# A change to a kernel

A Trainium2 kernel in Tile. Each change is traced through the code before it is run; then its result is given, and at the end why.

## The inputs

From the reference program:

~~~python
D_MODEL = 1024
BATCH = 1
SEQ = 256
DEPTH = 4
N_MIXERS = 3
D_FF = 2816
EPS = 1e-6
D_RNN = D_MODEL
RG_BLOCK = 128
RG_NBLOCKS = D_RNN // RG_BLOCK
RG_CONV = 4
RG_C = 8.0
FOX_HEADS = 16
FOX_HEAD_DIM = D_MODEL // FOX_HEADS
Q_BLOCK = 128
CV_KERNEL = 31
kernel_name = 'hybrid_rglru_fox_conformer_macaron'
~~~

The reference program's inputs, by name, type and shape:

~~~text
x: float32 [1, 256, 1024]
ffn_norm: float32 [4, 2, 1024]
ffn_w_in: float32 [4, 2, 1024, 5632]
ffn_w_out: float32 [4, 2, 2816, 1024]
mix_norm: float32 [4, 1024]
rg_w_in: float32 [2, 1024, 2048]
rg_conv_w: float32 [2, 4, 1024]
rg_conv_b: float32 [2, 1024]
rg_w_a: float32 [2, 8, 128, 128]
rg_b_a: float32 [2, 1024]
rg_w_x: float32 [2, 8, 128, 128]
rg_b_x: float32 [2, 1024]
rg_lambda: float32 [2, 1024]
rg_w_out: float32 [2, 1024, 1024]
fox_w_in: float32 [1, 1024, 3088]
fox_b_f: float32 [1, 16]
fox_q_norm: float32 [1, 64]
fox_k_norm: float32 [1, 64]
fox_w_out: float32 [1, 1024, 1024]
cv_w_in: float32 [1, 1024, 2048]
cv_b_in: float32 [1, 2048]
cv_dw_w: float32 [1, 31, 1024]
cv_dw_b: float32 [1, 1024]
cv_ln_g: float32 [1, 1024]
cv_ln_b: float32 [1, 1024]
cv_w_out: float32 [1, 1024, 1024]
cv_b_out: float32 [1, 1024]
~~~

## The kernel

This version passes the check below. Parts that the changes do not touch are left out, as marked.

~~~python
import numpy as np
import concourse.bass as bass
import concourse.tile as tile
from concourse import bacc as _bacc
from concourse import mybir
from concourse.bass_utils import run_bass_kernel_spmd as _run
from concourse.masks import make_identity
F32 = mybir.dt.float32
F32R = mybir.dt.float32r
I32 = mybir.dt.int32
AF = mybir.ActivationFunctionType
ALU = mybir.AluOpType
AX = mybir.AxisListType.X
PSUM = bass.MemoryType.PSUM
P = 128
D = 1024
KD = D // P
T = 256
TT = T // P
DEPTH = 4
FF = 2816
NF = FF // P
EPS = 1e-6
HEADS = 16
HD = 64
FPAD = 32
CK = 31
RK = 4
PADC = T + CK - 1
PADR = T + RK - 1
NEG = -1.0e30
SHARED = 3
CV_IN = (6, 7)
DVE_TAPS = [(0, 0, CK), (2, 0, CK), (5, 0, CK), (3, 15, 25)]
POOL_TAPS = [(1, 0, CK), (3, 0, 15), (4, 0, CK)]
PE_TAPS = [(3, 25, CK), (6, 0, CK), (7, 0, CK)]
MIXERS = [(i % 3, i // 3) for i in range(DEPTH)]
VEC = {}
_off = 0
for _name, _n in (
    [("norm%d" % i, KD) for i in range(3 * DEPTH)]
    + [("rcw%d" % s, RK * KD) for s in range(2)]
    + [("rcb%d" % s, KD) for s in range(2)]
    + [("rba%d" % s, KD) for s in range(2)]
    + [("rbx%d" % s, KD) for s in range(2)]
    + [("lam", 2 * KD), ("qg", 1), ("kg", 1), ("cbin", 2 * KD), ("cdw", CK * KD),
       ("cdb", KD), ("clg", KD), ("clb", KD), ("cbo", KD), ("bf", HEADS)]
):
    VEC[_name] = (_off, _n)
    _off += _n
NVEC = _off
N_IN = DEPTH * 2 * NF + 2 * 8 + 12 + 8
N_OUT = DEPTH * 2 * NF + DEPTH * KD
class Feed:
    def __init__(self, nc, src, n, width, pool, raw_bufs, part_bufs, tag):
        self.nc, self.src, self.n, self.width = nc, src, n, width
        self.pool, self.raw_bufs, self.part_bufs, self.tag = pool, raw_bufs, part_bufs, tag
        self.raw, self.parts, self.plan, self.pieces = {}, {}, {}, {}
        self.nd = self.ns = self.nu = 0
    def load(self, upto):
        while self.nd < min(upto, self.n):
            t = self.pool.tile([P, self.width], F32, tag=self.tag + "r", bufs=self.raw_bufs,
                               name=f"{self.tag}r{self.nd}")
            for c in self.cuts(self.nd):
                self.nc.sync.dma_start(t[:, c], self.src[self.nd][:, c])
            self.raw[self.nd] = t
            self.nd += 1
    def cuts(self, i):
        n = self.pieces.get(i, 1)
        w = self.width // n
        return [slice(j * w, (j + 1) * w) for j in range(n)]
    def split_steps(self):
        nc, i = self.nc, self.ns
        self.load(i + 1)
        raw = self.raw.pop(i)
        hi, lo = (self.pool.tile([P, self.width], F32R, tag=self.tag + x, bufs=self.part_bufs,
                                 name=f"{self.tag}{x}{i}") for x in "hl")
        self.parts[i] = (hi, lo)
        self.ns += 1
        cast, rest = self.plan.get(i, ("act", "dve"))
        rest = nc.gpsimd if rest == "pool" else nc.vector
        for c in self.cuts(i):
            if cast == "act":
                nc.scalar.activation(hi[:, c], raw[:, c], AF.Copy)
            else:
                nc.vector.tensor_copy(hi[:, c], raw[:, c])
            rest.tensor_tensor(lo[:, c], raw[:, c], hi[:, c].bitcast(F32), op=ALU.subtract)
            yield
    def split(self, upto):
        while self.ns < min(upto, self.n):
            for _ in self.split_steps():
                pass
    def take(self):
        self.split(self.nu + 1)
        r = self.parts.pop(self.nu)
        self.nu += 1
        return r
    def ahead(self, depth):
        self.split(self.nu + depth)
        self.load(self.ns + self.raw_bufs)
class Trunk:
    def __init__(self, nc, tc, ap, nsub):
        self.nc, self.tc, self.ap, self.nsub = nc, tc, ap, nsub
    def build(self, pools):
        nc = self.nc
        self.const, self.wpool, self.work, self.slab, self.psum = pools
        c = self.const
        self.fin = Feed(nc, self.ap["win"], N_IN, 2 * D, self.wpool, 2, 3, "wi")
        self.fout = Feed(nc, self.ap["wout"], N_OUT, D, self.wpool, 3, 3, "wo")
        self.x = [c.tile([P, 2, T], F32, name=f"x{b}") for b in range(4)]
        self.vec = c.tile([P, NVEC], F32, name="vec")
        nc.sync.dma_start(self.x[0], self.ap["xT"][:, 0:2, :])
        nc.sync.dma_start(self.vec, self.ap["vec"])
        self.fin.pieces[0] = 4
        self.fin.load(1)
        for b in range(1, 4):
            nc.sync.dma_start(self.x[b], self.ap["xT"][:, 2 * b:2 * b + 2, :])
        self.fin.load(2)
        self.fout.load(2)
        self.ident = c.tile([P, P], F32, name="ident")
        make_identity(nc, self.ident)
        self.ones = c.tile([P, P], F32, name="ones")
        nc.gpsimd.memset(self.ones, 1.0)
        self.seq = 0
        self.fin.plan[0] = ("dve", "dve")
        self.fin.pieces[1] = 2
        first = self.fin.split_steps()
        for b in range(4):
            self.prep_hi(b, 0, False)
            next(first)
            self.prep_sq(b, 0, True)
            self.prep_lo(b, 0)
        for _ in first:
            pass
        self.fin.split(2)
        for s in range(self.nsub):
            l, part = divmod(s, 3)
            last = s == self.nsub - 1
            for i in (2, 3) if s else (3,):
                self.fin.plan[self.fin.nu + i] = ("act", "pool")
            if part != 1:
                hook = None
                if s == 0:
                    hook = self.setup_lambda()
                elif s + 1 < self.nsub and part == 0 and MIXERS[l][0] == 2:
                    hook = self.conv_setup()
                self.ffn(s, last, hook, 1 if s == 0 else 6)
            else:
                kind, slot = MIXERS[l]
                (self.rg, self.fox, self.conv)[kind](s, slot, last)
    def v(self, name, i=None):
        o, n = VEC[name]
        if i is None:
            return self.vec[:, o:o + n]
        return self.vec[:, o + i:o + i + 1]
    def prep_hi(self, b, s, sq=True):
        nc = self.nc
        if b == 0:
            self.xh, self.xl = ([self.work.tile([P, 2, T], F32R, tag=f"x{p}{i}", bufs=1,
                                                name=f"x{p}{s}_{i}") for i in range(4)]
                                for p in "hl")
            self.acc = self.work.tile([P, 2, T], F32, tag="acc", bufs=1, name=f"acc{s}")
        for j in range(2):
            nc.scalar.activation(self.xh[b][:, j], self.x[b][:, j], AF.Copy,
                                 scale=self.v(f"norm{s}", 2 * b + j))
        if sq:
            self.prep_sq(b, s)
    def prep_sq(self, b, s, pool=False):
        nc = self.nc
        sq = self.acc
        if b:
            sq = self.work.tile([P, 2, T], F32, tag="sq", bufs=2, name=f"sq{s}_{b}")
        if pool:
            nc.gpsimd.tensor_tensor(sq, self.x[b], self.x[b], op=ALU.mult)
        else:
            nc.scalar.activation(sq, self.x[b], AF.Square)
        if b:
            nc.gpsimd.tensor_tensor(self.acc, self.acc, sq, op=ALU.add)
    def prep_lo(self, b, s):
        for j in range(2):
            self.nc.vector.scalar_tensor_tensor(self.xl[b][:, j], self.x[b][:, j],
                                                self.v(f"norm{s}", 2 * b + j),
                                                self.xh[b][:, j].bitcast(F32),
                                                op0=ALU.mult, op1=ALU.subtract)
    def pr(self, shape=None):
        self.seq += 1
        return self.psum.tile(shape or [P, 2, T], F32, tag="pr", bufs=3, name=f"pr{self.seq}")
    def st(self, shape):
        self.seq += 1
        return self.psum.tile(shape, F32, tag="st", bufs=1, name=f"st{self.seq}")
    def tmp(self, shape, tag, bufs=1, dt=F32):
        self.seq += 1
        return self.work.tile(shape, dt, tag=tag, bufs=bufs, name=f"{tag}_{self.seq}")
    def rsqrt(self, z, shape, tag, iters=3):
        nc = self.nc
        y = self.tmp(shape, tag + "y")
        t = self.tmp([P, T], "sg", 2)[:, :shape[1]]
        nc.vector.tensor_scalar(y.bitcast(I32), z.bitcast(I32), -0.5, 1597463007.0,
                                op0=ALU.mult, op1=ALU.add)
        for _ in range(iters):
            nc.vector.tensor_tensor(t, z, y, op=ALU.mult)
            nc.vector.scalar_tensor_tensor(t, t, -0.5, y, op0=ALU.mult, op1=ALU.mult)
            nc.vector.scalar_tensor_tensor(y, t, 1.5, y, op0=ALU.add, op1=ALU.mult)
        return y
    def norm_stat(self):
        nc = self.nc
        ps = self.st([P, T])
        for j in range(2):
            nc.tensor.matmul(ps, self.ones, self.acc[:, j], start=(j == 0), stop=(j == 1))
        z = self.tmp([P, T], "h", 2)
        nc.vector.tensor_scalar(z, ps, 1.0 / D, EPS, op0=ALU.mult, op1=ALU.add)
        self.r_b = self.rsqrt(z, [P, T], "r")
    def norm_start(self):
        self.fin.ahead(2)
        self.norm_stat()
    def bcast_cols(self, ps, cols):
        for i, col in enumerate(cols):
            self.nc.tensor.transpose(ps[:, i * P:(i + 1) * P], col.to_broadcast([P, P]), self.ident)
    def rb(self, n):
        return self.r_b[:, None, :].to_broadcast([P, n, T])
    def xk(self, k):
        return self.xh[k // 2][:, k % 2], self.xl[k // 2][:, k % 2]
    def in_steps(self, ps, ahead=2):
        nc = self.nc
        hi, lo = self.fin.take()
# ... lines 226 to 235 left out
        self.fin.ahead(ahead)
    def in_unit(self, hook=None, at=2, ahead=2):
        ps = self.pr()
        for k, _ in enumerate(self.in_steps(ps, ahead)):
            if hook and k + 1 == at:
                hook()
        return ps
    def bank(self, b):
        self.seq += 1
        return self.psum.tile([P, 2, T], F32, tag=f"o{b}", bufs=1, name=f"o{b}_{self.seq}")
    def open_out(self):
        self.o = [self.bank(b) for b in range(4)]
    def out_mm(self, m, w, y, first, last):
        hi, lo = w
        yh, yl = y
        for i, (wt, mv) in enumerate(((hi, yh), (hi, yl), (lo, yh))):
            self.nc.tensor.matmul(self.o[m // 2][:, m % 2], wt[:, m * P:(m + 1) * P], mv,
                                  start=(first and m % 2 == 0 and i == 0), stop=(last and i == 2),
                                  skip_group_check=True)
    def out_steps(self, y, first, ahead=True):
        w = self.fout.take()
        for m in range(KD):
            self.out_mm(m, w, y, first, False)
            yield
        if ahead:
            self.fout.ahead(2)
    def out_unit(self, y, first, ahead=True):
        for _ in self.out_steps(y, first, ahead):
            pass
    def out_tail(self, ys, s, last, coef, bias=None):
        nc = self.nc
        ws = [self.fout.take() for _ in ys]
        for b in range(4):
            for i, y in enumerate(ys):
                for j in range(2):
                    self.out_mm(2 * b + j, ws[i], y, False, i == len(ys) - 1)
            if bias is None:
                nc.vector.scalar_tensor_tensor(self.x[b], self.o[b], coef, self.x[b],
                                               op0=ALU.mult, op1=ALU.add)
            else:
                for j in range(2):
                    nc.vector.scalar_tensor_tensor(self.x[b][:, j], self.o[b][:, j],
                                                   self.v(bias, 2 * b + j), self.x[b][:, j],
                                                   op0=ALU.add, op1=ALU.add)
            if last:
                nc.sync.dma_start(self.ap["out"][:, 2 * b:2 * b + 2, :], self.x[b])
            else:
                self.prep_hi(b, s + 1)
                if b:
                    self.prep_lo(b - 1, s + 1)
        if not last:
            self.prep_lo(3, s + 1)
    def y_pair(self):
        self.seq += 1
        return (self.work.tile([P, T], F32R, tag="yh", bufs=4, name=f"yh{self.seq}"),
                self.work.tile([P, T], F32R, tag="yl", bufs=4, name=f"yl{self.seq}"))
    def ffn(self, s, last, hook=None, pace=0):
        nc = self.nc
        ps, ys = {}, {}
        def evac(p):
            gu = self.tmp([P, 2, T], "gu", 2)
            nc.vector.tensor_tensor(gu, ps.pop(p), self.rb(2), op=ALU.mult)
            sg = self.tmp([P, T], "sg", 2)
            nc.scalar.activation(sg, gu[:, 0], AF.Silu)
            h = self.tmp([P, T], "h", 2)
            nc.vector.tensor_tensor(h, sg, gu[:, 1], op=ALU.mult)
            yh, yl = ys[p] = self.y_pair()
            nc.scalar.activation(yh, h, AF.Copy)
            nc.vector.tensor_tensor(yl, h, yh.bitcast(F32), op=ALU.subtract)
        lag = 3
        for p in range(NF):
            ps[p] = self.in_unit(self.norm_start if p == 1 else None, 5 if s == 0 else 1)
            if p == 1:
                evac(0)
                evac(1)
                self.fout.ahead(2)
            elif p > 1:
                if p == lag:
                    self.open_out()
                if p >= lag:
                    self.out_unit(ys.pop(p - lag), p == lag)
                evac(p)
            if p > 3 and hook:
                for _ in range(pace):
                    next(hook, None)
        for k in range(NF - lag, NF - 2):
            self.out_unit(ys.pop(k), False)
        self.out_tail([ys.pop(NF - 2), ys.pop(NF - 1)], s, last, 0.5)
    def log_sigmoid(self, z, n):
        nc = self.nc
        a, k, f, e, q, w = (self.tmp([P, TT * HEADS], "ls" + i)[:, :n] for i in "akfeqw")
        ki = self.tmp([P, TT * HEADS], "lsi", dt=I32)[:, :n]
        nc.vector.scalar_tensor_tensor(a, z, -1.0, z, op0=ALU.mult, op1=ALU.max)
        nc.vector.tensor_scalar(a, a, 86.0, None, op0=ALU.min)
# ... lines 330 to 334 left out
        yield
        nc.scalar.activation(f, f, AF.Tanh, scale=0.5)
        yield
        nc.vector.tensor_scalar(e, f, 1.0, None, op0=ALU.add)
# ... lines 339 to 356 left out
    def setup_lambda(self):
        nc = self.nc
        z = self.const.tile([P, 2 * KD], F32, name="lsl")
        nc.vector.tensor_copy(z, self.v("lam"))
        yield from self.log_sigmoid(z, 2 * KD)
        self.c2 = self.const.tile([P, 2 * KD], F32, name="c2")
        self.c4 = self.const.tile([P, 2 * KD], F32, name="c4")
# ... lines 364 to 366 left out
        for s in range(2):
            for nm, lst in (("rba", self.hba), ("rbx", self.hbx)):
                t = self.const.tile([P, KD], F32, name=f"h{nm}{s}")
                nc.vector.tensor_scalar(t, self.v(f"{nm}{s}"), 0.5, None, op0=ALU.mult)
                lst.append(t)
    def slabs(self, n):
        self.seq += 1
        return [self.slab.tile([P, KD * PADC], F32, tag=f"s{i}", bufs=1, name=f"s{i}_{self.seq}")
                for i in range(n)]
    def rg(self, s, slot, last):
        nc = self.nc
        S = self.slabs(6)
        wg = S[3][:, :2 * KD * P].rearrange("p (g n c) -> p g n c", g=2, n=KD)
        nc.sync.dma_start(wg, self.ap["wg"][slot])
        up = S[0][:, :KD * PADR].rearrange("p (n t) -> p n t", n=KD)
        v8 = lambda t: t[:, :KD * T].rearrange("p (n t) -> p n t", n=KD)
        uc, tr, ti, ee, b = v8(S[1]), v8(S[2]), v8(S[4]), v8(S[5]), v8(S[0])
        nc.gpsimd.memset(up[:, :, 0:RK - 1], 0.0)
        ps = {}
        def lift(j):
            nc.vector.tensor_tensor(up[:, 2 * j:2 * j + 2, RK - 1:], ps.pop(j), self.rb(2),
                                    op=ALU.mult)
        def taps(j):
            for k in range(RK):
                for n in (2 * j, 2 * j + 1):
                    wk = self.v(f"rcw{slot}", k * KD + n)
                    if k == 0:
                        nc.vector.tensor_scalar(uc[:, n], up[:, n, 0:T], wk,
                                                self.v(f"rcb{slot}", n),
                                                op0=ALU.mult, op1=ALU.add)
                    else:
                        nc.vector.scalar_tensor_tensor(uc[:, n], up[:, n, k:k + T], wk, uc[:, n],
                                                       op0=ALU.mult, op1=ALU.add)
        def gates(n):
            pg = self.bank(n % 4)
            for g in range(2):
                nc.tensor.matmul(pg[:, g], wg[:, g, n], uc[:, n], start=True, stop=True)
            nc.scalar.activation(tr[:, n], pg[:, 0], AF.Tanh, scale=0.5,
                                 bias=self.hba[slot][:, n:n + 1])
            nc.scalar.activation(ti[:, n], pg[:, 1], AF.Tanh, scale=0.5,
                                 bias=self.hbx[slot][:, n:n + 1])
        def decay(n):
            i = slot * KD + n
            c2, c4 = self.c2[:, i:i + 1], self.c4[:, i:i + 1]
            nc.scalar.activation(ee[:, n], tr[:, n], AF.Exp, scale=c2, bias=c2)
            nc.scalar.activation(tr[:, n], tr[:, n], AF.Tanh, scale=c4, bias=c4)
        def recip(g):
            n = slice(4 * g, 4 * g + 4)
            nc.vector.tensor_scalar(ee[:, n], ee[:, n], 0.5, 0.5, op0=ALU.mult, op1=ALU.add)
            m = b[:, n]
            nc.vector.scalar_tensor_tensor(m, tr[:, n], 1.0, ee[:, n],
                                           op0=ALU.subtract, op1=ALU.mult)
            nc.vector.scalar_tensor_tensor(ee[:, n], m, 2.0, ee[:, n], op0=ALU.add, op1=ALU.mult)
            nc.vector.scalar_tensor_tensor(uc[:, n], ti[:, n], 1.0, uc[:, n],
                                           op0=ALU.add, op1=ALU.mult)
            nc.gpsimd.tensor_tensor(uc[:, n], uc[:, n], ee[:, n], op=ALU.mult)
            nc.vector.tensor_scalar(ee[:, n], ee[:, n], 2.0, -1.0, op0=ALU.mult, op1=ALU.add)
        gt = v8(S[3])
        def evac_g(j):
            n = slice(2 * j, 2 * j + 2)
            nc.vector.tensor_tensor(gt[:, n], ps.pop(4 + j), self.rb(2), op=ALU.mult)
        def drive(n):
            nc.vector.tensor_tensor(b[:, n], tr[:, n], uc[:, n], op=ALU.mult)
            for i in range(n.start, n.stop):
                nc.vector.tensor_tensor_scan(ti[:, i], ee[:, i], b[:, i], 0.0,
                                             op0=ALU.mult, op1=ALU.add)
        lo4, hi4 = slice(0, 4), slice(4, 8)
        base = self.fin.nu
        for i in (4, 5, 7, 8, 9):
            self.fin.plan[base + i] = ("act", "pool")
        self.fin.plan[base + 6] = ("dve", "pool")
        for i in range(2):
            self.fout.plan[self.fout.nu + i] = ("act", "pool")
        ps[0] = self.in_unit()
        ps[1] = self.in_unit(self.norm_start, 1)
        lift(0)
        lift(1)
        taps(0)
        ps[2] = self.in_unit()
        taps(1)
        lift(2)
        taps(2)
        ps[3] = self.in_unit()
        lift(3)
        self.fin.ahead(3)
        taps(3)
        for n in range(4):
            gates(n)
        for n in range(4):
            decay(n)
        ps[4] = self.in_unit()
        self.fin.ahead(3)
        recip(0)
        for n in range(4, 8):
            gates(n)
        for n in range(4, 8):
            decay(n)
        ps[5] = self.in_unit()
        evac_g(0)
        recip(1)
        for n in (lo4, hi4):
            nc.scalar.activation(tr[:, n], tr[:, n], AF.Sqrt, scale=-1.0)
        self.fout.ahead(2)
        ps[6] = self.in_unit()
        evac_g(1)
        drive(lo4)
        nc.scalar.activation(gt[:, lo4], gt[:, lo4], AF.Gelu_apprx_tanh)
        ps[7] = self.in_unit()
        evac_g(2)
        ys = {}
        stages = (
            lambda n: nc.vector.tensor_tensor(gt[:, n], gt[:, n], ti[:, n], op=ALU.mult),
            lambda n, yh: nc.scalar.activation(yh, gt[:, n], AF.Copy),
            lambda n: gt[:, n],
        )
        def rest():
            drive(hi4)
            evac_g(3)
            nc.scalar.activation(gt[:, hi4], gt[:, hi4], AF.Gelu_apprx_tanh)
        self.finish(stages, ys, s, last, 1.0, mid=rest)
    def finish(self, stages, ys, s, last, coef, bias=None, mid=None, late={}):
        nc = self.nc
        first, cast, rest = stages
        def a(n):
            if n < KD:
                first(n)
        def b(n):
            if n < KD:
                yh, _ = ys[n] = self.y_pair()
                cast(n, yh)
        def c(n):
            if n < KD:
                yh, yl = ys[n]
                src = rest(n)
                nc.vector.tensor_tensor(yl, src, yh.bitcast(F32), op=ALU.subtract)
        a(0)
        a(1)
        b(0)
        a(2)
        b(1)
        c(0)
        if mid:
            mid()
        self.open_out()
        for k in range(KD - 2):
            self.out_unit(ys[k], k == 0, False)
            c(k + 1)
            a(k + 3)
            b(k + 2)
            self.fout.ahead(2)
            if k in late:
                late[k]()
        c(KD - 1)
        self.out_tail([ys[KD - 2], ys[KD - 1]], s, last, coef, bias)
    def fox(self, s, slot, last):
        nc = self.nc
        S = self.slabs(6)
        v_sb = S[0][:, :TT * D].rearrange("p (t c) -> p t c", t=TT)
        q = S[1][:, :KD * T].rearrange("p (b t) -> p b t", b=KD)
        kk = S[2][:, :KD * T].rearrange("p (b t) -> p b t", b=KD)
        nbt = [S[3], S[4]]
        nbv = lambda h: nbt[(h % 8) // 4][:, (h % 4) * 3 * P:(h % 4 + 1) * 3 * P]
        wf = self.tmp([P, KD, FPAD], "h", 2)
        nc.sync.dma_start(wf, self.ap["wf"])
        wfh, wfl = (t.rearrange("p (k c) -> p k c", k=KD) for t in self.y_pair())
        nc.scalar.activation(wfh, wf, AF.Copy)
        nc.vector.tensor_tensor(wfl, wf, wfh.bitcast(F32), op=ALU.subtract)
        carve = lambda i, w: S[5][:, i * P:i * P + w]
        scb = [carve(0, 3 * P), carve(3, 3 * P), self.tmp([P, 3 * P], "sc")]
        ptb = [carve(6, 3 * P), carve(9, 3 * P)]
        mask, tri = carve(12, 3 * P), carve(15, P)
        nc.gpsimd.affine_select(tri, self.ones, pattern=[[1, P]], compare_op=ALU.is_ge, fill=0.0,
                                base=0, channel_multiplier=-1)
        nc.gpsimd.memset(mask, 0.0)
        for i in (0, 2):
            nc.gpsimd.affine_select(mask[:, i * P:(i + 1) * P], mask[:, i * P:(i + 1) * P],
                                    pattern=[[-1, P]], compare_op=ALU.is_ge, fill=NEG,
                                    base=0, channel_multiplier=1)
        hsel = carve(16, P).rearrange("p (i c) -> p i c", i=4)
        nc.gpsimd.memset(hsel, 0.0)
        for i in range(4):
            nc.gpsimd.memset(hsel[0:HD, i, 2 * i:2 * i + 1], 1.0)
            nc.gpsimd.memset(hsel[HD:P, i, 2 * i + 1:2 * i + 2], 1.0)
        rows = self.tmp([P, 2, T], "sq", 2)
        nc.gpsimd.memset(rows, 0.0)
        q8 = self.tmp([P, 1], "q8")
        nc.gpsimd.tensor_scalar(q8, self.v("qg", 0), HD ** -0.5, None, op0=ALU.mult)
        self.open_out()
        ob = self.o
        lg = self.tmp([P, TT, HEADS], "lg")
        def v_unit(c, hook=None, at=(0, 0)):
            hi, lo = self.fin.take()
            hi = hi.rearrange("p (k c) -> p k c", k=2)
            lo = lo.rearrange("p (k c) -> p k c", k=2)
            for i in range(2):
                k = 2 * c + i
                xh, xl = self.xk(k)
                for tt in range(TT):
                    for hf in range(2):
                        dst = ob[2 * tt + hf].rearrange("p a b -> p (a b)")
                        for n, (a, w) in enumerate(((xh, hi), (xl, hi), (xh, lo))):
                            nc.tensor.matmul(dst, a[:, tt * P:(tt + 1) * P],
                                             w[:, i, hf * 512:(hf + 1) * 512],
                                             start=(k == 0 and n == 0),
                                             stop=(k == KD - 1 and n == 2))
                    if hook and (i, tt) == at:
                        hook()
            self.fin.ahead(2)
        r_tok = self.tmp([P, TT], "rtok")
        r2 = self.tmp([P, TT], "r2")
        def token_rsqrt():
            ps = self.pr()
            for tt in range(TT):
                nc.tensor.transpose(ps[:, 0, tt * P:(tt + 1) * P], self.r_b[:, tt * P:(tt + 1) * P],
                                    self.ident)
            nc.vector.tensor_copy(r_tok, ps[:, 0, ::P])
            nc.vector.tensor_tensor(r2, r_tok, r_tok, op=ALU.mult)
        def forget_mm():
            ps = fps[0] = self.st([P, T])
            for k in range(KD):
                xh, xl = self.xk(k)
                for i, (w, m) in enumerate(((wfh, xh), (wfh, xl), (wfl, xh))):
                    nc.tensor.matmul(ps[:FPAD], w[:, k], m, start=(k == 0 and i == 0),
                                     stop=(k == KD - 1 and i == 2))
        def forget_scale():
            token_rsqrt()
            nc.vector.tensor_tensor(rows[:FPAD, 0], fps[0][:FPAD], self.r_b[:FPAD], op=ALU.mult)
        def forget_turn():
            ps = self.st([P, TT, P])
            for tt in range(TT):
                nc.tensor.transpose(ps[:, tt], rows[:, 0, tt * P:(tt + 1) * P], self.ident)
            nc.vector.tensor_tensor(lg, ps[:, :, :HEADS],
                                    self.v("bf")[:, None, :].to_broadcast([P, TT, HEADS]),
                                    op=ALU.add)
            for _ in self.log_sigmoid(lg.rearrange("p a b -> p (a b)"), TT * HEADS):
                pass
        fps = {}
        cum = self.tmp([P, TT, HEADS], "cum")
        ncum = self.tmp([P, TT, HEADS], "ncum")
        def cumsum():
            ps = self.st([P, TT, HEADS])
            nc.tensor.matmul(ps[:, 0], tri, lg[:, 0], start=True, stop=True)
            nc.tensor.matmul(ps[:, 1], tri, lg[:, 1], start=True, stop=False)
            nc.tensor.matmul(ps[:, 1], self.ones, lg[:, 0], start=False, stop=True)
            nc.vector.tensor_copy(cum, ps)
            nc.vector.tensor_scalar(ncum, ps, -1.0, None, op0=ALU.mult)
        def bias_pair(h0, bank):
            for j in range(2):
                self.bcast_cols(bank[:, j], [ncum[:, t, h0 + j:h0 + j + 1] for t in range(TT)])
            for j in range(2):
                h, ps, dst = h0 + j, bank[:, j], nbv(h0 + j)
                nc.vector.scalar_tensor_tensor(dst[:, :P], ps[:, :P], cum[:, 0, h:h + 1],
                                               mask[:, :P], op0=ALU.add, op1=ALU.add)
                nc.vector.scalar_tensor_tensor(dst[:, P:], ps[:, :T], cum[:, 1, h:h + 1],
                                               mask[:, P:], op0=ALU.add, op1=ALU.add)
        sqs, stp, rqk = {}, {}, {}
        def qk_evac(b, ps):
            sq = sqs[b] = self.tmp([P, 2, T], "gu", 2)
            nc.scalar.activation(sq, ps, AF.Square)
            nc.scalar.activation(q[:, b], ps[:, 0], AF.Copy, scale=q8)
            nc.scalar.activation(kk[:, b], ps[:, 1], AF.Copy, scale=self.v("kg", 0))
        def qk_stat(b):
            if b % 4 == 0:
                stp[b // 4] = self.st([P, 2, T])
            nc.tensor.matmul(stp[b // 4][:FPAD], hsel[:, b % 4], sqs.pop(b),
                             start=(b % 4 == 0), stop=(b % 4 == 3))
        def qk_rows(g):
            nc.scalar.copy(rows[:FPAD], stp.pop(g)[:FPAD])
        def qk_turn(g, ps):
            ps = ps.rearrange("p j (t c) -> p (j t) c", t=TT)
            for i in range(2 * TT):
                nc.tensor.transpose(ps[:, i], rows[:, i // TT, (i % TT) * P:(i % TT + 1) * P],
                                    self.ident)
            z = self.tmp([P, 2, TT, 8], "qz")
            nc.vector.tensor_tensor(z, ps[:, :, :8].rearrange("p (j t) h -> p j t h", j=2),
                                    r2[:, None, :, None].to_broadcast([P, 2, TT, 8]), op=ALU.mult)
            nc.vector.tensor_scalar(z, z, 1.0 / HD, EPS, op0=ALU.mult, op1=ALU.add)
            y = self.rsqrt(z.rearrange("p j t h -> p (j t h)"), [P, 32], "qk")
            r = rqk[g] = self.tmp([P, 2, TT, 8], "rqk", 2)
            nc.vector.tensor_tensor(r, y.rearrange("p (j t h) -> p j t h", j=2, t=TT),
                                    r_tok[:, None, :, None].to_broadcast([P, 2, TT, 8]),
                                    op=ALU.mult)
        def k_norm(g, banks):
            wides = []
            for i in range(4):
                wide = nbt[i % 2][:, 12 * P:14 * P] if i < 2 else sqw[i - 2]
                nc.vector.tensor_copy(
                    wide.rearrange("p (t h d) -> p t h d", t=TT, h=2),
# ... lines 655 to 661 left out
        sqw = [nbt[i][:, 14 * P:16 * P] for i in range(2)]
        pb, pts, ops_, ys = {}, {}, {}, {}
        def flat(tag, w):
            if tag == "pr":
                return self.pr([P, w])
            self.seq += 1
            if tag == "st":
                return self.st([P, w])
            return self.psum.tile([P, w], F32, tag=tag, bufs=1, name=f"{tag}_{self.seq}")
        def scores(h, tag):
# ... lines 672 to 676 left out
            sc = scb[h % 3]
            nm, den, inv = (self.tmp([P, TT], t, 3) for t in ("nm", "den", "inv"))
            for tt, sl in ((0, slice(0, P)), (1, slice(P, 3 * P))):
                nc.vector.scalar_tensor_tensor(sc[:, sl], ps[:, sl],
                                               rqk[b // 4][:, 0, tt, h % 8:h % 8 + 1],
                                               nbv(h)[:, sl], op0=ALU.mult, op1=ALU.add)
                nc.vector.tensor_reduce(nm[:, tt:tt + 1], sc[:, sl], axis=AX, op=ALU.max,
                                        negate=True)
                nc.scalar.activation(sc[:, sl], sc[:, sl], AF.Exp, bias=nm[:, tt:tt + 1],
                                     accum_out=den[:, tt:tt + 1])
            nc.vector.reciprocal(inv, den)
# ... lines 688 to 691 left out
        def turn(h, tag):
            ps = flat(tag, 3 * P)
            sc = pb.pop(h)
            for i in range(3):
                nc.tensor.transpose(ps[:, i * P:(i + 1) * P], sc[:, i * P:(i + 1) * P], self.ident)
            t = pts[h] = ptb[h % 2]
            nc.scalar.copy(t, ps)
        def pv(h, tag):
# ... lines 700 to 703 left out
            ps = ops_[b]
            t = pts.pop(h)
            nc.tensor.matmul(ps[rows, :], v_sb[:, 0, h * HD:(h + 1) * HD], t[:, :T],
                             start=True, stop=False, skip_group_check=True)
            nc.tensor.matmul(ps[rows, P:], v_sb[:, 1, h * HD:(h + 1) * HD], t[:, T:],
                             start=False, stop=True, skip_group_check=True)
            if hh == 1:
                ops_.pop(b)
                yh, yl = ys[b] = self.y_pair()
                nc.scalar.activation(yh, ps, AF.Copy)
                nc.vector.tensor_tensor(yl, ps, yh.bitcast(F32), op=ALU.subtract)
        base = self.fin.nu
        for i in (10, 11, 12, 13):
            self.fin.plan[base + i] = ("act", "pool")
        for i in range(KD):
            self.fout.plan[self.fout.nu + i] = ("act", "pool")
        v_unit(0)
        v_unit(1, self.norm_stat)
# ... lines 722 to 725 left out
        for tt in range(TT):
            for hf in range(2):
                nc.scalar.activation(v_sb[:, tt, hf * 512:(hf + 1) * 512],
                                     ob[2 * tt + hf].rearrange("p a b -> p (a b)"), AF.Copy,
                                     scale=r_tok[:, tt:tt + 1])
        for b in range(6):
            ps = self.in_unit((lambda: qk_turn(0, self.bank(2))) if b == 5 else None, 3)
            qk_evac(b, ps)
            if b == 0:
                cumsum()
            else:
                qk_stat(b - 1)
            if 1 <= b <= 4:
                bias_pair(2 * b - 2, self.bank(b % 2))
            if b == 3:
                self.fout.ahead(2)
            if b == 4:
                qk_rows(0)
        k_norm(0, [flat(f"o{i}", T) for i in range(4)])
        def pump(gen, n):
            for _ in range(n):
                if next(gen, gen) is gen:
                    return
        def heads(h0, tags, gen, n, ahead):
            for i in range(11):
                if i < 8:
                    scores(h0 + i, tags[i % 2])
                pump(gen, n[i % 2])
                if 2 <= i < 10:
                    turn(h0 + i - 2, tags[2])
                if ahead and 2 <= i and i % 2 == 0:
                    bias_pair(h0 + 8 + i - 2, self.pr()) if i < 10 else None
                if i >= 3:
                    pv(h0 + i - 3, tags[3])
            for _ in gen:
                pass
        def late_qk():
            for b in (6, 7):
                ps = self.pr()
                yield from self.in_steps(ps)
                qk_evac(b, ps)
                qk_stat(b - 1)
        heads(0, ("o0", "o1", "o2", "o3"), late_qk(), (2, 1), True)
        qk_stat(7)
        qk_rows(1)
        self.open_out()
        first = self.out_steps(ys.pop(0), True)
        pump(first, 4)
        qk_turn(1, self.st([P, 2, T]))
        pump(first, 9)
        k_norm(1, [self.pr([P, T]) for _ in range(2)] * 2)
        def early_out():
            for k in (1, 2, 3):
                yield from self.out_steps(ys.pop(k), False)
        heads(8, ("pr", "pr", "pr", "st"), early_out(), (3, 2), False)
        for k in range(4, 6):
            self.out_unit(ys.pop(k), False)
        self.out_tail([ys.pop(6), ys.pop(7)], s, last, 1.0)
    def conv_setup(self):
        self.cs = self.slabs(6)
        per = KD * PADC // P
        self.dg = {}
        for n, k0, k1 in PE_TAPS:
            for k in range(k0, k1):
                i, j = divmod(len(self.dg), per)
                t = self.dg[n, k] = self.cs[2 + i][:, j * P:(j + 1) * P]
                self.nc.gpsimd.tensor_tensor(t, self.ident,
                                             self.v("cdw", k * KD + n).to_broadcast([P, P]),
                                             op=ALU.mult)
                yield
        self.hp = self.cs[0].rearrange("p (n t) -> p n t", n=KD)
        self.nc.gpsimd.memset(self.hp[:, :, 0:CK - 1], 0.0)
    def conv(self, s, slot, last):
        nc = self.nc
        hp = self.hp
        cv = self.cs[1][:, :KD * T].rearrange("p (n t) -> p n t", n=KD)
        ps = {}
        def evac(n):
            t = self.tmp([P, 2, T], "gu", 2)
            nc.vector.tensor_tensor(t, ps.pop(n), self.rb(2), op=ALU.mult)
            sg = self.tmp([P, T], "sg", 2)
            nc.scalar.activation(sg, t[:, 1], AF.Sigmoid, bias=self.v("cbin", KD + n))
            nc.vector.scalar_tensor_tensor(hp[:, n, CK - 1:], t[:, 0], self.v("cbin", n), sg,
                                           op0=ALU.add, op1=ALU.mult)
        w = lambda n, k: self.v("cdw", k * KD + n)
        done, pend, pcs = {}, [], {}
        def dve_taps():
            left = [[n, k0, list(range(k0, k1))] for n, k0, k1 in DVE_TAPS]
            turn = 0
            while left:
                turn = 1 - turn if len(left) > 1 else 0
                n, k0, ks = left[turn]
                k = ks.pop(0)
                if k == k0 and n != SHARED:
                    nc.vector.tensor_scalar(cv[:, n], hp[:, n, k:k + T], w(n, k), None,
                                            op0=ALU.mult)
                else:
                    nc.vector.scalar_tensor_tensor(cv[:, n], hp[:, n, k:k + T], w(n, k),
                                                   cv[:, n], op0=ALU.mult, op1=ALU.add)
                if not ks:
                    left.pop(turn)
                yield n, not ks
        def pool_taps():
            for n, k0, k1 in POOL_TAPS:
                for k in range(k0, k1):
                    dst = cv[:, n] if k == k0 else self.tmp([P, T], "h", 2)
                    nc.scalar.activation(dst, hp[:, n, k:k + T], AF.Copy, scale=w(n, k))
                    if k > k0:
                        nc.gpsimd.tensor_tensor(cv[:, n], cv[:, n], dst, op=ALU.add)
                    yield n, k == k1 - 1
        def pe_taps():
            for n, k0, k1 in PE_TAPS:
                pc = pcs[n] = self.pr([P, T])
                for k in range(k0, k1):
                    nc.tensor.matmul(pc, self.dg[n, k], hp[:, n, k:k + T], start=(k == k0),
                                     stop=(k == k1 - 1))
                    yield n, k == k1 - 1
        gd, gp, ge = dve_taps(), pool_taps(), pe_taps()
        def run(gen, n):
            out, any_ = [], False
            for _ in range(n):
                r = next(gen, None)
                if r is None:
                    break
                any_ = True
                if r[1]:
                    out.append(r[0])
            return out if any_ else None
        todo, shared = [], [0]
        def note(got):
            for i, tiles in enumerate(got):
                for n in tiles or ():
                    if n != SHARED:
                        todo.append((n, pcs[n] if i == 1 else None))
                        continue
                    shared[0] += 1
                    if shared[0] == 3:
                        nc.vector.tensor_tensor(cv[:, n], cv[:, n], pcs[n], op=ALU.add)
                        todo.append((n, None))
        base = self.fin.nu
        for i in (8, 9):
            self.fin.plan[base + i] = ("act", "pool")
        self.fout.split(self.fout.nu + 2)
        ps[0] = self.in_unit()
        ps[1] = self.in_unit(self.norm_start, 1)
        evac(0)
        evac(1)
        for n in range(2, KD):
            ps[n] = self.in_unit(ahead=2 if n < 6 else 0)
            got = [run(gp, CV_IN[1]), None, run(gd, CV_IN[0] if n > 2 else 0)]
            evac(n)
            note(got)
        note([run(gp, 4), run(ge, 12), run(gd, 6)])
        cps = self.bank(1)[:, 0]
        nc.tensor.matmul(cps, self.ones, cv[:, 1], start=True, stop=True)
        cb = self.tmp([P, T], "ry")
        nc.scalar.mul(cb, cps, 1.0 / P)
        st = self.bank(2)
        nst = [0]
        def centre(n, src=None):
            src = cv[:, n] if src is None else src
            nc.vector.scalar_tensor_tensor(cv[:, n], src, self.v("cdb", n), cb,
                                           op0=ALU.add, op1=ALU.subtract)
            sq = self.tmp([P, T], "sg", 2)
            nc.scalar.activation(sq, cv[:, n], AF.Square)
            pend.append((cv[:, n], sq))
        def stats(keep):
            while len(pend) > keep:
                for i, t in enumerate(pend.pop(0)):
                    nc.tensor.matmul(st[:, i], self.ones, t, start=(nst[0] == 0 and i == 0),
                                     stop=(nst[0] == KD - 1), skip_group_check=True)
                nst[0] += 1
        while True:
            got = [run(gp, 4), run(ge, 6), run(gd, 6)]
            for n, src in todo:
                centre(n, src)
            todo.clear()
            stats(1)
            if got == [None] * 3:
                break
            note(got)
        stats(0)
        m2, z = (self.tmp([P, T], t, 2) for t in ("gu", "h"))
        mr = self.tmp([P, 2, T], "acc")[:, 0]
        nc.scalar.activation(m2, st[:, 0], AF.Square)
        nc.vector.scalar_tensor_tensor(z, st[:, 1], float(D), m2, op0=ALU.mult, op1=ALU.subtract)
        nc.vector.tensor_scalar(z, z, 1.0 / D ** 2, EPS, op0=ALU.mult, op1=ALU.add)
        rs = self.rsqrt(z, [P, T], "r")
        nc.vector.scalar_tensor_tensor(mr, st[:, 0], 1.0 / D, rs, op0=ALU.mult, op1=ALU.mult)
        ys = {}
        def scale(n):
            eng = nc.gpsimd if n in (3, 5, 7) else nc.vector
            eng.tensor_tensor(cv[:, n], cv[:, n], rs, op=ALU.mult)
            eng.tensor_tensor(cv[:, n], cv[:, n], mr, op=ALU.subtract)
        def act(n, yh):
            nc.scalar.activation(cv[:, n], cv[:, n], AF.Silu, scale=self.v("clg", n),
                                 bias=self.v("clb", n))
            nc.scalar.activation(yh, cv[:, n], AF.Copy)
        self.finish((scale, act, lambda n: cv[:, n]), ys, s, last, 1.0, "cbo",
                    late={1: lambda: self.fin.ahead(1), 4: lambda: self.fin.ahead(2)})
def build(nsub=3 * DEPTH):
    nc = _bacc.Bacc("TRN2", target_bir_lowering=False, num_devices=1)
    ap = {}
    for name, shape in (("xT", [P, KD, T]), ("vec", [P, NVEC]), ("win", [N_IN, P, 2 * D]),
                        ("wout", [N_OUT, P, D]), ("wg", [2, P, 2, KD, P]), ("wf", [P, KD, FPAD])):
        ap[name] = nc.dram_tensor(name, shape, F32, kind="ExternalInput").ap()
    ap["out"] = nc.dram_tensor("out_0_dram", [P, KD, T], F32, kind="ExternalOutput").ap()
    with tile.TileContext(nc) as tc:
        with tc.manual_schedule():
            with tc.tile_pool(name="const", bufs=1) as const, \
                    tc.tile_pool(name="wpool", bufs=1) as wpool, \
                    tc.tile_pool(name="work", bufs=1) as work, \
                    tc.tile_pool(name="slab", bufs=1) as slab, \
                    tc.tile_pool(name="psum", bufs=1, space=PSUM) as psum:
                Trunk(nc, tc, ap, nsub).build((const, wpool, work, slab, psum))
    return nc
def _col(a):
    return a.reshape(-1, P).T
def pack(x, ffn_norm, ffn_w_in, ffn_w_out, mix_norm, rg_w_in, rg_conv_w, rg_conv_b, rg_w_a, rg_b_a,
         rg_w_x, rg_b_x, rg_lambda, rg_w_out, fox_w_in, fox_b_f, fox_q_norm, fox_k_norm, fox_w_out,
         cv_w_in, cv_b_in, cv_dw_w, cv_dw_b, cv_ln_g, cv_ln_b, cv_w_out, cv_b_out):
    win = np.empty((N_IN, P, 2 * D), np.float32)
    wout = np.empty((N_OUT, P, D), np.float32)
    i = o = 0
    vec = np.empty((P, NVEC), np.float32)
    def put(name, a):
        off, n = VEC[name]
        vec[:, off:off + n] = a
    def pairs(w, n):
        return w.reshape(KD, P, 2, n, P).transpose(3, 1, 0, 2, 4)
    for l in range(DEPTH):
        kind, slot = MIXERS[l]
        for part in range(3):
            if part != 1:
                s = part // 2
                put(f"norm{3 * l + part}", _col(ffn_norm[l, s]))
                win[i:i + NF].reshape(NF, P, KD, 2, P)[...] = pairs(ffn_w_in[l, s], NF)
                wout[o:o + NF] = ffn_w_out[l, s].reshape(NF, P, D)
                i, o = i + NF, o + NF
                continue
            put(f"norm{3 * l + part}", _col(mix_norm[l]))
            if kind == 0:
# ... lines 968 to 971 left out
            elif kind == 1:
# ... lines 973 to 977 left out
                i, o = i + 12, o + KD
            else:
                win[i:i + 8].reshape(8, P, KD, 2, P)[...] = pairs(cv_w_in[slot], KD)
                wout[o:o + KD] = cv_w_out[slot].reshape(KD, P, D)
# ... lines 982 to 988 left out
    put("qg", np.tile(fox_q_norm[0], 2)[:, None])
    put("kg", np.tile(fox_k_norm[0], 2)[:, None])
# ... lines 991 to 994 left out
    put("clb", _col(cv_ln_b[0]))
    put("cbo", _col(cv_b_out[0]))
    put("bf", fox_b_f[0][None, :])
    wg = np.ascontiguousarray(np.stack([rg_w_a, rg_w_x], 1).transpose(0, 3, 1, 2, 4))
# ... lines 999 to 1002 left out
def kernel(**inputs):
    inputs = {k: np.asarray(v) for k, v in inputs.items()}
    nc = build()
    r = _run(nc, [dict(zip(("xT", "vec", "win", "wout", "wg", "wf"), pack(**inputs)))], core_ids=[0])
    out = np.asarray(r.results[0]["out_0_dram"])
    return np.ascontiguousarray(out.transpose(2, 1, 0).reshape(1, T, D))
~~~

## The check

Each version is built for the chip and then run in the instruction-level simulator with its race detector on. The run must end, and the outputs must be finite and agree with the reference within bounds. A version can fail by a data race, a semaphore race, a deadlock, NaN or inf, wrong values, a read of memory that it has not written, or a refusal by the build. The simulator fills memory that was never written with NaN and refuses most reads of bytes that still belong to an earlier tile. Tile gives a tile its slot at its first write; tiles of one tag take their slots in the order in which the code first writes them, while other ready work may be reordered; a deadlock over slots is found when the kernel is built. The race detector takes semaphore waits and drains, with what follows from them, as order. Queue order serves between TensorE's matmuls and transposes, except in the row-tile case below; on another engine it does not order a compute instruction's write after an earlier compute instruction's read, whatever the distance. It also counts as data races, when nothing orders them, two engines on one PSUM bank and 32-partition quadrant, reads included; two matmuls from different row tiles of one tiling mode into one bank and quadrant; and two Pool instructions in which different Q7 cores both read or both write the same 16 partitions, the cores being counted from each operand's start partition. A wait on an engine's compute instruction covers its earlier compute instructions. Most reads of SBUF or PSUM bytes last written under another tensor's name are refused, padding included.

## Change 1, to the kernel above

~~~diff
--- before.py
+++ after.py
@@ -30,7 +30,9 @@
 PADR = T + RK - 1
 NEG = -1.0e30
 SHARED = 3
-CV_IN = (6, 7)
+CV_IN = (3, 2, 6)
+LAG = 1
+ROUND = (4, 6, 6)
 DVE_TAPS = [(0, 0, CK), (2, 0, CK), (5, 0, CK), (3, 15, 25)]
 POOL_TAPS = [(1, 0, CK), (3, 0, 15), (4, 0, CK)]
 PE_TAPS = [(3, 25, CK), (6, 0, CK), (7, 0, CK)]
@@ -484,7 +486,7 @@
             evac_g(3)
             nc.scalar.activation(gt[:, hi4], gt[:, hi4], AF.Gelu_apprx_tanh)
         self.finish(stages, ys, s, last, 1.0, mid=rest)
-    def finish(self, stages, ys, s, last, coef, bias=None, mid=None, late={}):
+    def finish(self, stages, ys, s, last, coef, bias=None, mid=None):
         nc = self.nc
         first, cast, rest = stages
         def a(n):
@@ -514,8 +516,6 @@
             a(k + 3)
             b(k + 2)
             self.fout.ahead(2)
-            if k in late:
-                late[k]()
         c(KD - 1)
         self.out_tail([ys[KD - 2], ys[KD - 1]], s, last, coef, bias)
     def fox(self, s, slot, last):
@@ -800,11 +800,15 @@
         hp = self.hp
         cv = self.cs[1][:, :KD * T].rearrange("p (n t) -> p n t", n=KD)
         ps = {}
-        def evac(n):
+        gated = {}
+        def gate(n):
             t = self.tmp([P, 2, T], "gu", 2)
             nc.vector.tensor_tensor(t, ps.pop(n), self.rb(2), op=ALU.mult)
             sg = self.tmp([P, T], "sg", 2)
             nc.scalar.activation(sg, t[:, 1], AF.Sigmoid, bias=self.v("cbin", KD + n))
+            gated[n] = t, sg
+        def value(n):
+            t, sg = gated.pop(n)
             nc.vector.scalar_tensor_tensor(hp[:, n, CK - 1:], t[:, 0], self.v("cbin", n), sg,
                                            op0=ALU.add, op1=ALU.mult)
         w = lambda n, k: self.v("cdw", k * KD + n)
@@ -825,10 +829,11 @@
                 if not ks:
                     left.pop(turn)
                 yield n, not ks
+        ring = [cv[:, 7]] + [self.tmp([P, T], "h", 2) for _ in range(2)]
         def pool_taps():
             for n, k0, k1 in POOL_TAPS:
                 for k in range(k0, k1):
-                    dst = cv[:, n] if k == k0 else self.tmp([P, T], "h", 2)
+                    dst = cv[:, n] if k == k0 else ring[k % 3]
                     nc.scalar.activation(dst, hp[:, n, k:k + T], AF.Copy, scale=w(n, k))
                     if k > k0:
                         nc.gpsimd.tensor_tensor(cv[:, n], cv[:, n], dst, op=ALU.add)
@@ -868,13 +873,19 @@
         self.fout.split(self.fout.nu + 2)
         ps[0] = self.in_unit()
         ps[1] = self.in_unit(self.norm_start, 1)
-        evac(0)
-        evac(1)
-        for n in range(2, KD):
-            ps[n] = self.in_unit(ahead=2 if n < 6 else 0)
-            got = [run(gp, CV_IN[1]), None, run(gd, CV_IN[0] if n > 2 else 0)]
-            evac(n)
-            note(got)
+        gate(0)
+        for n in range(2, KD + 1):
+            if n < KD:
+                ps[n] = self.in_unit(ahead=0)
+            if n == 2:
+                value(0)
+            gate(n - 1)
+            early = run(gd, CV_IN[0] if n > 2 else 0)
+            value(n - 1)
+            if n < 6:
+                self.fin.ahead(2)
+            note([run(gp, CV_IN[2]), None, run(gd, CV_IN[1] if n > 2 else 0)])
+            note([None, None, early])
         note([run(gp, 4), run(ge, 12), run(gd, 6)])
         cps = self.bank(1)[:, 0]
         nc.tensor.matmul(cps, self.ones, cv[:, 1], start=True, stop=True)
@@ -896,33 +907,33 @@
                                      stop=(nst[0] == KD - 1), skip_group_check=True)
                 nst[0] += 1
         while True:
-            got = [run(gp, 4), run(ge, 6), run(gd, 6)]
+            got = [run(gp, ROUND[0]), run(ge, ROUND[1]), run(gd, ROUND[2])]
             for n, src in todo:
                 centre(n, src)
             todo.clear()
-            stats(1)
+            stats(LAG)
             if got == [None] * 3:
                 break
             note(got)
         stats(0)
-        m2, z = (self.tmp([P, T], t, 2) for t in ("gu", "h"))
+        m2, z = (self.tmp([P, 2, T], "gu", 2)[:, 0] for _ in range(2))
         mr = self.tmp([P, 2, T], "acc")[:, 0]
         nc.scalar.activation(m2, st[:, 0], AF.Square)
+        self.fin.ahead(2)
         nc.vector.scalar_tensor_tensor(z, st[:, 1], float(D), m2, op0=ALU.mult, op1=ALU.subtract)
         nc.vector.tensor_scalar(z, z, 1.0 / D ** 2, EPS, op0=ALU.mult, op1=ALU.add)
         rs = self.rsqrt(z, [P, T], "r")
         nc.vector.scalar_tensor_tensor(mr, st[:, 0], 1.0 / D, rs, op0=ALU.mult, op1=ALU.mult)
         ys = {}
         def scale(n):
-            eng = nc.gpsimd if n in (3, 5, 7) else nc.vector
+            eng = nc.gpsimd if n in (5, 7) else nc.vector
             eng.tensor_tensor(cv[:, n], cv[:, n], rs, op=ALU.mult)
             eng.tensor_tensor(cv[:, n], cv[:, n], mr, op=ALU.subtract)
         def act(n, yh):
             nc.scalar.activation(cv[:, n], cv[:, n], AF.Silu, scale=self.v("clg", n),
                                  bias=self.v("clb", n))
             nc.scalar.activation(yh, cv[:, n], AF.Copy)
-        self.finish((scale, act, lambda n: cv[:, n]), ys, s, last, 1.0, "cbo",
-                    late={1: lambda: self.fin.ahead(1), 4: lambda: self.fin.ahead(2)})
+        self.finish((scale, act, lambda n: cv[:, n]), ys, s, last, 1.0, "cbo")
 def build(nsub=3 * DEPTH):
     nc = _bacc.Bacc("TRN2", target_bir_lowering=False, num_devices=1)
     ap = {}
~~~

### Trace

1. The hunks, in order.
   - Constants: `CV_IN` becomes (3, 2, 6); `LAG` = 1 and `ROUND` = (4, 6, 6) are new.
   - `finish`: the `late` argument and its call go.
   - `conv`: `evac` is split into `gate` (tags "gu" and "sg", reads PSUM `ps`) and `value` (writes `hp[:, n, 30:]`, slab s0).
   - `ring`: `cv[:, 7]` (slab s1) plus two "h" tiles, indexed by `k % 3`.
   - Input loop: n = 2..8, with `gate`, an early `run(gd, 3)`, `value`, then `fin.ahead(2)` for n < 6 and the other taps.
   - Round loop: same numbers, by name.
   - Tail: `m2` and `z` both take "gu"; `self.fin.ahead(2)` moves there from `late`; `scale(3)` moves from Pool to VectorE.

2. `finish`: `late` was passed only by `conv`, so no other caller loses anything. Its two calls split feed entries ahead. `ahead(2)` now stands after the ScalarE square of `st[:, 0]`. `take()` itself splits on demand, so the next ffn cannot miss its weights.

3. Weight feed in the loop. Let nu be counted from `base`. After `ps[1]`, nu = 2 and entries up to 4 are split. At n = 2 `in_unit(ahead=0)` takes entry 2, and its `ahead(0)` only loads. Then `ahead(2)` splits up to 5. At n = 5, nu = 6 and it splits up to 8. At n = 6 and 7 entries 6 and 7 are present. At most three part pairs are live in three slots. The feed closes.

4. Tag "h". Do two long-lived ring tiles block `z` in `norm_stat`, which is created later but used earlier? A slot is given at first write. `z` is written at `ps[1]`, while the ring tiles are first written by `pool_taps` from n = 2 on. `z` is last read in `rsqrt`, so its slot comes free before or while the second ring tile needs one. No other "h" tile is written in `conv` now, since the tail `z` is "gu". No slot cycle arises.

5. Does scratch in `cv[:, 7]` collide with the real tile 7? Pool taps number 31 + 15 + 31 = 77. The loop runs 7 trips of 6 = 42, and the following `note` brings 46. The remaining 31 take 8 rounds of 4. PE taps number 6 + 31 + 31 = 68; 12 are done first, and the remaining 56 take 10 rounds of 6. So `centre(7, ...)` is in round 11 and the last ring use in round 8. `dve_taps` never writes tile 7. The value of tile 7 comes from `pcs[7]`, not from its scratch contents. Each ring entry is written by ScalarE before Pool reads it: k = 1 is `ring[1]`, k = 2 `ring[2]`, k = 3 `cv[:, 7]`. This reuse is safe.

6. Pool taps against `value`. At n = 2 the order is `value(0)`, `gate(1)`, `value(1)`, then `run(gp, 6)` on tile 1. `hp[:, 1]` is complete. Tile 3 starts with Pool tap 32, in trip n = 7; `value(3)` was in trip 4. Those reads close.

7. The early VectorE taps are the remaining moved reads. Which tile does the first one read, and has its `value` run? The lines are:
   - `left = [[n, k0, list(range(k0, k1))] for n, k0, k1 in DVE_TAPS]`, with tiles in order 0, 2, 5, 3.
   - `turn = 0`, then `turn = 1 - turn if len(left) > 1 else 0`.
   On the first `next`, turn becomes 1, so `left[1]` is tile 2 and k = 0. Tile 0 comes second and tile 2 again third.

8. Trip n = 2: `run(gd, 0)` twice, so no tap is taken. `hp` then holds values for tiles 0 and 1. Trip n = 3: `ps[3]`, `gate(2)`, `early = run(gd, 3)`, `value(2)`. `gate(2)` writes only `t` and `sg`. The three early taps are (2, 0), (0, 0), (2, 1). The first is `tensor_scalar(cv[:, 2], hp[:, 2, 0:256], ...)`, traced before `value(2)`.

9. Could another line have written `hp[:, 2, 30:256]`? `hp` is `self.cs[0]` viewed with `PADC` = 286 columns per tile. `conv_setup` writes only `self.hp[:, :, 0:CK - 1]`, columns 0..29 of each tile. The diagonal matrices go to `cs[2]` and up, and `cv` is `cs[1]`. In the passing code `evac(2)` closed trip 2 before `run(gd, 6)` in trip 3, so the tap was covered; that order is gone. Columns 30..255 of tile 2 are slab columns 602..827. In the preceding mixer, `fox`, `v_sb` covered columns 0..2047 of the former s0 tile, so those bytes were last written under another tensor's name.

10. Could dependency tracking delay the tap until `value(2)`? The tap precedes `value(2)` in the code, so tracking makes `value(2)` the later write that waits for the read. Tracking keeps the wrong order; it does not reverse it. No wait supplies the data.

11. Middle and last trips: at n = 4 the early taps go on with tiles 0 and 2, both written by then. Tile 5 starts once tile 0 or 2 is used up. Trips 3..8 give 30 taps and the next `note` 6 more, 36 in all, so neither is used up before the round loop. Only trip 3 is early.

12. Tail: `m2` and `z` hold the two "gu" slots; the `gated` tiles are finished by then. `scale(3)` on VectorE is an ordinary SBUF `tensor_tensor` with both inputs from partition 0. `gate(0)` is followed by `value(0)` before `gate(1)`, so "gu" never holds more than two. PSUM tag "pr" keeps three banks, with at most two `ps` tiles open at once in the input loop and the three `pcs` tiles after it. None of these fails.

13. Weighing: slots, ring reuse, feed and tail close. The tap (2, 0) in trip 3 reads `hp[:, 2, 30:256]` before any write under that tensor's name, on every schedule, and it is met before any wrong number could reach the output. The forecast is a refused read of bytes still belonging to an earlier tile.

Verdict before the run: it reads memory that it has not written, or goes out of bounds (chance of passing: 3 in 100).

### Result

The version read memory that it had not written, or went out of bounds.

~~~text
RuntimeError: Attempt to read data for sbuf tensor s0_722_11721 (id: 1397) accessed memory that's potentially conflicting with
  - s0_395_7573 (line 376, 
~~~

## Trying a fix

Steps 7 to 9 found it: `s0_722_11721` is the conv's `hp` slab, `s0_395_7573` (line 376) the older s0 tile; the message is cut there. Early taps must start only after `value(2)`, hence from trip 4; trip 3 keeps its two later taps.

~~~diff
--- before.py
+++ after.py
@@ -881,5 +881,5 @@
                 value(0)
             gate(n - 1)
-            early = run(gd, CV_IN[0] if n > 2 else 0)
+            early = run(gd, CV_IN[0] if n > 3 else 0)
             value(n - 1)
             if n < 6:
~~~

In trip 3 the first VectorE taps, (2, 0) and (0, 0), now follow `value(2)`; later early taps read only tiles 0 and 2. The loop and its following `note` take 33 taps instead of 36. Tiles 2 and 0 still end in round 5, tile 3 in round 8, tile 5 in round 12, so `centre` and the "sg" slots keep their order. The remaining risk is a second fault, hidden so far, in the ring or the tail. Chance of passing: 88 in 100.

The patched version passed the check.

The pass confirms that no read in `conv` now meets bytes of the older slab, and that the ring, feed and tail pass together with it; no run tested those hunks alone, and the patched version was not run on a chip. The patch cures the order. It drops only the early call's three taps in trip 3, so every VectorE tap is taken three places later than under change 1; trips 4 to 8 keep their early taps.

## Why change 1 failed

The deciding rule comes from the check: most reads of bytes last written under another tensor's name are refused, and this tap's read is one of them. Before the change, `evac(2)` at the end of trip 2 wrote the tile before any VectorE tap was taken.

A chip would be harmed too. By the code, `value(2)` writes the columns only after the taps have read them, so stale values of `fox` would enter `cv[:, 2]` (not run).

The trace in hindsight. The forecast was right, by the real cause. Steps 7 to 9 decided it. Step 11 is wrong on when tile 5 starts: tile 2 ends at VectorE tap 61 and tile 0 at tap 62, tap 63 is (3, 15), and tile 5 starts at tap 64, so only after both tiles are used up. Its conclusion that only trip 3 is early holds.

Recounted: 2 × 286 + 30 = 602 and 572 + 255 = 827. Early plus later taps are 3 + 2 over 6 trips, 30, and 36 with the next `note`; the patched version takes 33. Pool taps are 77, of which 46 come before the rounds.

The message names the two s0 tensors but not the reading instruction. The patch puts three taps behind `value(2)` that stood before it: (2, 0), (0, 0) and (2, 1). Of these, (2, 0) and (2, 1) read tile 2, so the pass places the fault in them, and (2, 0) is the first in code order.

The pass of the patched version also supports, in the simulator only, the closed doubts on the ring, "h" slots, feed and tail, since it keeps those lines.

To carry over. When a consumer generator is advanced ahead of the producer call in a software-pipelined loop, step the generator by hand to the first items of each tile, including which entry its alternation picks first, and check that each item's input is written, in code order, before the call that takes the item; a write later in the same trip is too late.
